# A change to a kernel

A Trainium2 kernel in Tile. Each change is traced through the code before it is run; then its result is given, and at the end why.

## The inputs

From the reference program:

~~~python
D_MODEL = 1024
BATCH = 1
SEQ = 512
DEPTH = 1
EPS = 1e-6
NEG_INF = -1e30
FORCE_SCORE = 1e4
N_BRANCH = 3
GMLP_WIDTH = 1024
GMLP_GROUPS = 4
GMLP_GROUP_DIM = GMLP_WIDTH // GMLP_GROUPS
GMLP_CHUNK = 128
NSA_HEADS = 16
NSA_KV_GROUPS = 4
NSA_HEAD_DIM = 64
NSA_HPG = NSA_HEADS // NSA_KV_GROUPS
NSA_Q_WIDTH = NSA_HEADS * NSA_HEAD_DIM
NSA_KV_WIDTH = NSA_KV_GROUPS * NSA_HEAD_DIM
CMP_BLOCK = 32
CMP_STRIDE = 16
CMP_HIDDEN = 256
SEL_BLOCK = 64
SEL_TOP_N = 16
WINDOW = 512
NSA_Q_CHUNK = 64
RNN_WIDTH = 1024
RNN_HEADS = 16
RNN_HEAD_DIM = RNN_WIDTH // RNN_HEADS
CONV_WIDTH = 4
LRU_C = 8.0
D_FF = -(-8 * D_MODEL // (3 * 256)) * 256
IN_SPLITS = (GMLP_WIDTH, GMLP_WIDTH, NSA_Q_WIDTH, 6 * NSA_KV_WIDTH, N_BRANCH * NSA_HEADS, RNN_WIDTH, RNN_WIDTH, N_BRANCH * D_MODEL)
D_IN = sum(IN_SPLITS)
kernel_name = "hybrid_gmlp_nsa_rglru_block"
~~~

The reference program's inputs, by name, type and shape:

~~~text
x: float32 [1, 512, 1024]
g_pre_mix: float32 [1, 1024]
g_post_mix: float32 [1, 1024]
g_pre_ffn: float32 [1, 1024]
g_post_ffn: float32 [1, 1024]
w_in: float32 [1, 1024, 9776]
gmlp_ln_g: float32 [1, 1024]
gmlp_ln_b: float32 [1, 1024]
gmlp_ws: float32 [1, 4, 128, 128]
gmlp_bs: float32 [1, 4, 128]
nsa_pe_k: float32 [1, 32, 64]
nsa_pe_v: float32 [1, 32, 64]
nsa_wk1: float32 [1, 2048, 256]
nsa_wk2: float32 [1, 256, 64]
nsa_wv1: float32 [1, 2048, 256]
nsa_wv2: float32 [1, 256, 64]
rnn_conv_w: float32 [1, 4, 1024]
rnn_conv_b: float32 [1, 1024]
rnn_wa: float32 [1, 16, 64, 64]
rnn_ba: float32 [1, 1024]
rnn_wx: float32 [1, 16, 64, 64]
rnn_bx: float32 [1, 1024]
rnn_lam: float32 [1, 1024]
w_br_a: float32 [1, 1024, 1024]
w_br_b: float32 [1, 1024, 1024]
w_br_c: float32 [1, 1024, 1024]
w_o: float32 [1, 1024, 1024]
w_ffn_in: float32 [1, 1024, 5632]
w_ffn_out: float32 [1, 2816, 1024]
~~~

## The kernel

This version passes the check below. Parts that the changes do not touch are left out, as marked.

~~~python
from contextlib import ExitStack
import concourse.bass as bass
import concourse.tile as tile
from concourse import mybir
from concourse._compat import with_exitstack
import concourse._compat as _compat
def _quiet(msg, *args, **kwargs):
    pass
_compat.warn_once_per_call_stack = _quiet
_compat.log.warn_once_per_call_stack = _quiet
try:
    import concourse.bass as _b
    _b.log.warn_once_per_call_stack = _quiet
except Exception:
    pass
F32 = mybir.dt.float32
F32R = mybir.dt.float32r
I32 = mybir.dt.int32
AF = mybir.ActivationFunctionType
OP = mybir.AluOpType
PSUM = bass.MemoryType.PSUM
S = 512
D = 1024
NK = 8
G = 4
NCMP = 31
NFF = 22
EPS = 1e-6
GELU_K = 0.044715
GELU_C = 0.7978845608028654
V_PRE, V_POST, V_PREF, V_POSTF, V_LNG, V_LNB = 0, 8, 16, 24, 32, 40
V_CW, V_CB, V_BA, V_BX, V_LAM = 48, 80, 88, 96, 104
NVEC = 112
T_XR, T_U, T_CMP, T_QKV, T_MG = 0, 16, 24, 28, 40
OUT_SHAPE = (S, D)
@with_exitstack
def hybrid_block(ctx: ExitStack, tc: tile.TileContext, A, out):
    nc = tc.nc
    V, SC, GP, PE, SY = nc.vector, nc.scalar, nc.gpsimd, nc.tensor, nc.sync
    const = ctx.enter_context(tc.tile_pool(name="const", bufs=1))
    mid = ctx.enter_context(tc.tile_pool(name="mid", bufs=1))
    stage = ctx.enter_context(tc.tile_pool(name="stage", bufs=2))
    merge = ctx.enter_context(tc.tile_pool(name="merge", bufs=1))
    wts = ctx.enter_context(tc.tile_pool(name="wts", bufs=2))
    big = ctx.enter_context(tc.tile_pool(name="big", bufs=1))
    phase = [None]
    TAGS = {"h": 4, "y": 4, "m": 2}
    PHASES = ({"slab": 3, "wab": 2, "vt": 2, "xc": 1, "tg": 2}, {"q": 2, "k": 1, "v": 1, "P": 2, "yb": 2, "mask": 1, "q32": 2, "tg": 1, "pc": 1},
              {"mo": 4, "x": 2, "gb": 1, "f": 1, "fx": 1})
    BANKS = [{"mm": 6, "tr": 2}, {"mm": 2, "sc": 2, "tr": 3, "o": 1}, {"mm": 6, "tr": 2}]
    psum = [None, None, None]
    def next_banks(i):
        if psum[0]:
            psum[0].__exit__(None, None, None)
        psum[0] = tc.tile_pool(name=f"psum{i}", bufs=1, space=PSUM, reuse_waits="tile")
        psum[1:] = psum[0].__enter__(), BANKS[i]
    def next_phase(i):
        if phase[0]:
            phase[0].__exit__(None, None, None)
        phase_pool.clear()
        phase[0] = tc.tile_pool(name=f"phase{i}", bufs=1, reuse_waits="tile")
        pool = phase[0].__enter__()
        for t in PHASES[i]:
            phase_pool[t] = (pool, PHASES[i][t])
    phase_pool = {}
    cnt = [0]
    def nm(s):
        cnt[0] += 1
        return f"{s}_{cnt[0]}"
    def slab(name, dt=F32, tag="slab", shape=(4, S)):
        pool, bufs = (merge if tag == "m" else big, TAGS[tag]) if tag in TAGS else phase_pool[tag]
        return pool.tile([128, *shape], dt, tag=tag, name=nm(name), bufs=bufs)
    def row(name, dt=F32, tag="row"):
        pool, bufs = phase_pool[tag] if tag in phase_pool else (mid, 6)
        return pool.tile([128, S], dt, tag=tag, name=nm(name), bufs=bufs)
    def bank(tag):
        return psum[1].tile([128, S], F32, tag=tag, name=nm(tag), bufs=psum[2][tag])
    class Pair:
        def __init__(self, name, dt=F32, tag="slab"):
            self.t = [slab(name, dt, tag) for _ in range(2)]
        def __getitem__(self, k):
            return self.t[k // 4][:, k % 4, :]
    def f32(ap):
        return ap.bitcast(F32)
    def split(src, hi, lo, lo_eng=None):
        res["hi"] = SC.activation(hi, src, AF.Copy)
        e = lo_eng or V
        if e is GP:
            GP.tensor_sub(lo, src, f32(hi))
        else:
            res["lo"] = V.tensor_sub(lo, src, f32(hi))
    res = {}
    wlist = []
    def w_in(*tiles):
        wlist.extend((A["w_in"][t], None) for t in tiles)
    def w_branch(i, j0=0, j1=8):
        for j in range(j0, j1):
            w_in(T_MG + 8 * i + j)
            wlist.append((A["w_br"][i, j], None))
    wlist += [(A["w_v"][i], None) for i in range(8)]
    w_in(T_CMP, *range(0, 8, 2), *range(1, 8, 2), *range(8, 16, 2), *range(9, 16, 2), T_CMP + 1)
    wlist.append((A["w_gate"], "gate"))
    w_in(T_CMP + 2, T_CMP + 3)
    w_in(T_MG + 16, T_MG + 17)
    for j in range(8):
        wlist.append((A["w_br"][2, j], None))
        if j < 6:
            w_in(T_MG + 18 + j)
    w_in(*range(T_U, T_U + 8), *range(T_QKV, T_QKV + 3))
    wlist += [(A["w_vp"][0, i], None) for i in range(2)]
    FILL = (3, 2, 3, 8)
    fill = []
    for j in range(8):
        fill += [(A["w_in"][T_MG + j], None), (A["w_br"][0, j], None)]
    for g in range(G):
        wlist += fill[:FILL[g]]
        fill = fill[FILL[g]:]
        if g < G - 1:
            w_in(*range(T_QKV + 3 * g + 3, T_QKV + 3 * g + 6))
        if g == 1:
            wlist += [(A["w_vp"][1, i], None) for i in range(2)]
    w_branch(1)
    wlist += [(A["w_o"][k], t) for k, t in enumerate(["h"] * 4 + ["f"] + ["m"] * 2 + [None])]
    HEAD, LAST, LASTV = 2, 2, 2
    WAIT, STEP = (5, 6, 7), (1, 1, 2)
    wlist += [(A["w_fi"][i], None if i < 2 else "h") for i in range(2 * HEAD)]
    wstop = [len(wlist)]
    NS = 9
    NP = NFF // 2 - NS
    wlist += [(A["w_fo"][i], "y" if i < 2 else None) for i in range(NP)]
    wfirst_half = len(wlist)
    wlist += [(A["w_fo"][NFF // 2 + i], "y" if NP - LAST <= i < NP - 2 else None) for i in range(NP)]
    wready = {}
    wnext = [0]
    wfirst = []
    def wload(upto):
        while wnext[0] < min(upto, wstop[0]):
            i = wnext[0]
            ap, tag = wlist[i]
            raw = stage.tile([128, 1024], F32, tag="raw", name=nm("raw"), bufs=2)
            parts = [slice(0, 512), slice(512, 1024)] if i == 0 else [slice(0, 1024)]
            for n, p in enumerate(parts):
                res["ld"] = (SC if i == n == 0 else SY).dma_start(raw[:, p], ap[:, p])
                if i == 0:
                    x_in(n + 1)
            if tag == "gate":
                hi = lo = wts.tile([128, 1024], F32R, tag="hi", name=nm("hi"), bufs=3)
                SC.activation(hi, raw, AF.Copy)
                r, h = (t.rearrange("p (k m) -> p k m", m=128)[:, :, 64:] for t in (raw, hi))
                V.tensor_sub(h, r, f32(h))
                wready[i] = (hi, lo)
                wnext[0] += 1
                continue
            if tag:
                u = slab("u", F32R, tag, (2, 1024))
                hi, lo = u[:, 0], u[:, 1]
            else:
                hi = wts.tile([128, 1024], F32R, tag="hi", name=nm("hi"), bufs=3)
                lo = wts.tile([128, 1024], F32R, tag="lo", name=nm("lo"), bufs=3)
            todo = [(raw[:, p], hi[:, p], lo[:, p], V) for p in parts]
            if i == 0:
                wfirst.extend(todo)
            else:
                split(*todo[0])
            wready[i] = (hi, lo)
            wnext[0] += 1
    wcur = [0]
    def unit():
        i = wcur[0]
        wcur[0] += 1
        wload(i + 3)
        return wready.pop(i)
    def passes(ps, hi, lo, xh, xl, m=128, n0=0, n1=S):
        t = 0
        for k in range(NK):
            for w, x in ((hi, xh), (hi, xl), (lo, xh)):
                res["mm"] = PE.matmul(ps[:m, n0:n1], w[:, k * 128:k * 128 + m], x[k][:, n0:n1], start=(t == 0),
                          stop=(t == 3 * NK - 1))
                t += 1
                if t % 6 == 0 and t < 3 * NK:
                    yield
    def half_passes(ps, hi, lo, i):
        t = 0
        n = slice(256 * i, 256 * i + 256)
        for k in range(NK):
            x = res["A"][i, k // 4]
            for w, l in ((hi, 0), (hi, 1), (lo, 0)):
                res["mm"] = PE.matmul(ps[:, n], w[:, k * 128:k * 128 + 128], x[:, l, k % 4, :], start=(t == 0),
                                      stop=(t == 3 * NK - 1))
                t += 1
                if t % 6 == 0 and t < 3 * NK:
                    yield
    def matrix(ps, xh, xl, m=128):
        hi, lo = unit()
        yield from passes(ps, hi, lo, xh, xl, m)
    next_phase(0)
    next_banks(0)
    def const0(shape, name):
        return phase_pool["slab"][0].tile(shape, F32, name=name, bufs=1)
    xt = Pair("xt", tag="m")
    def x_in(k):
        SY.dma_start(xt[k], A["xT"][:, k, :])
    x_in(0)
    vec = const0([128, NVEC], "vec")
    SY.dma_start(vec, A["vec"])
    wload(1)
    ones = const0([128, 128], "ones")
    V.memset(ones, 1.0)
    warm = const.tile([128, 1], F32, name="warm")
    V.memset(warm, 0.0)
    SC.activation(warm, warm, AF.Exp)
    ident = const.tile([128, 128], F32, name="ident")
    GP.memset(ident, 0.0)
    GP.affine_select(ident, ident, pattern=[[-1, 128]], compare_op=OP.not_equal, fill=1.0,
                     base=0, channel_multiplier=1)
    cmask = const.tile([128, 4, 32], F32, name="cmask")
    GP.memset(cmask, 0.0)
    GP.affine_select(cmask, cmask, pattern=[[128, 4], [-16, 32]], compare_op=OP.is_ge,
                     fill=-1e30, base=-31, channel_multiplier=1)
    V.memset(cmask[:, :, 31:32], -1e30)
    seen = const.tile([128, 1], F32, name="seen")
    GP.memset(seen, 1.0)
    GP.affine_select(seen, seen, pattern=[[0, 1]], compare_op=OP.is_ge, fill=0.0, base=-31,
                     channel_multiplier=1)
    eps = const.tile([128, 1], F32, name="eps")
    V.memset(eps, EPS)
    def rsqrt(dst, src, n, scale, eps):
        a = const.tile([128, 8], F32, tag="rs_a", name=nm("rs_a"), bufs=2)[:, :n]
        ib = const.tile([128, 8], I32, tag="rs_i", name=nm("rs_i"), bufs=2)[:, :n]
        t = const.tile([128, 8], F32, tag="rs_t", name=nm("rs_t"), bufs=2)[:, :n]
        V.tensor_scalar(a, src, scale, eps, op0=OP.mult, op1=OP.add)
        V.tensor_scalar(ib, a.bitcast(I32), 1, None, op0=OP.logical_shift_right)
        V.tensor_scalar(dst.bitcast(I32), ib, -1.0, float(0x5F3759DF), op0=OP.mult, op1=OP.add)
        for _ in range(3):
            V.tensor_mul(t, dst, dst)
            V.scalar_tensor_tensor(t, t, -0.5, a, op0=OP.mult, op1=OP.mult)
            V.scalar_tensor_tensor(dst, t, 1.5, dst, op0=OP.add, op1=OP.mult)
    def spread(ps, col):
        for c in range(4):
            PE.matmul(ps[:, c * 128:(c + 1) * 128], col[:, c:c + 1].to_broadcast([128, 128]), ident,
                      start=True, stop=True)
    pw = bank("mm")
    for _ in range(11):
# ... lines 244 to 246 left out
    def scaled(k):
        g = vec[:, V_PRE + k:V_PRE + k + 1]
        SC.activation(gh[k], xt[k], AF.Copy, scale=g)
        V.scalar_tensor_tensor(gl[k], xt[k], g, f32(gh[k]), op0=OP.mult, op1=OP.subtract)
# ... lines 251 to 266 left out
    ssx = const.tile([128, 4], F32, name="ssx")
    rstd = const.tile([128, 4], F32, name="rstd")
    rmul = const.tile([128, 3, 4], F32, name="rmul")
# ... lines 270 to 329 left out
    def gelu2(x, dst, c=None):
        s = row("gs")
        SC.activation(s, x, AF.Square, scale=GELU_K ** 0.5 if c is None else rmul[:, 0, c:c + 1])
        V.scalar_tensor_tensor(s, s, 1.0, x, op0=OP.add, op1=OP.mult)
        SC.activation(s, s, AF.Tanh, scale=GELU_C if c is None else rmul[:, 1, c:c + 1])
        V.scalar_tensor_tensor(dst, s, 1.0, x, op0=OP.add, op1=OP.mult)
    wab = {}
    def load_wab():
        raw = slab("wabr", shape=(NK, 2, 128))
# ... lines 339 to 353 left out
    def xr_tile(b, c):
# ... lines 355 to 360 left out
        def cw(w):
            return vec[:, V_CW + 8 * w + k:V_CW + 8 * w + k + 1]
# ... lines 363 to 366 left out
        X = [row("x0", F32R), row("x1", F32R)]
# ... lines 368 to 407 left out
    def rec_scan(b):
        r = rec[b]
        for c in range(4):
            k = 4 * b + c
            a, t, ti = (r[n][:, c, :] for n in ("R", "T", "TI"))
            V.scalar_tensor_tensor(t, a, 1.0, t, op0=OP.add, op1=OP.mult)
            V.tensor_mul(t, t, ti)
            yield
            V.tensor_tensor_scan(ti, a, t, 0.0, op0=OP.mult, op1=OP.add)
            yield
    def rg_tile(b, c):
        ps = bank("mm")
        yield from matrix(ps, hh, hl)
        gelu2(ps, rec[b]["GG"][:, c, :])
        rec[b]["gelu"] = c + 1
    def rec_out(b):
        yc["h", b], yc["l", b] = slab("ych", F32R, "y"), slab("ycl", F32R, "y")
        for c in range(4):
            while rec[b].get("gelu", 0) <= c:
                yield
            y = row("yc32")
            V.tensor_mul(y, rec[b]["TI"][:, c, :], rec[b]["GG"][:, c, :])
            split(y, yc["h", b][:, c, :], yc["l", b][:, c, :])
            yield
# ... lines 432 to 446 left out
    def v_half(f):
# ... lines 448 to 450 left out
        def product(c, i, kk, t, hi, lo):
            k = 2 * i + kk
            x, w = ((gh, hi), (gl, hi), (gh, lo))[t]
            res["mm"] = PE.matmul(b[c], x[k][:, c * 128:(c + 1) * 128], w[:, kk * 512:kk * 512 + 512],
                                  start=(k == 0 and t == 0), stop=(k == NK - 1 and t == 2))
        for i in range(4 - LASTV):
            hi, lo = unit()
            if f == 0:
# ... lines 459 to 464 left out
            for c in range(4):
# ... lines 466 to 468 left out
                yield
        us = [unit() for _ in range(LASTV)]
        for c in range(4):
            for i in range(LASTV):
                for kk in range(2):
                    for t in range(3):
                        product(c, 4 - LASTV + i, kk, t, *us[i])
                yield
            gelu2(b[c], gm["v"][c // 2][:, c % 2, f * 512:f * 512 + 512], c)
    def v_norm():
        st = const0([128, 4, 2, 6], "bnst")
        ag = const.tile([128, 4, 2], F32, name="bnag")
        sd = const.tile([128, 2, 4], F32, name="bnsd")
# ... lines 482 to 491 left out
        for c in range(4):
            v = gm["v"][c // 2][:, c % 2, :]
            V.tensor_scalar(v, v, sd[:, 0, c:c + 1], sd[:, 1, c:c + 1], op0=OP.mult, op1=OP.add)
            yield
    sums = tc.dram_tile([NS, 2, 128, 2, 512], F32, name="sums")
    def sums_prep(first):
        r = {}
        for _ in range(first):
            yield
        for s in range(NS + 1):
            if s:
                x = r[s - 1]
                with tc.issue_after(res["lo"].ins):
                    V.tensor_sub(x[:, 1, 0], x[:, 1, 1], x[:, 1, 0])
                V.tensor_add(x[:, 0, 0], x[:, 0, 0], x[:, 1, 0])
                V.tensor_tensor(x[:, :, 1], x[:, :, 1], x[:, 0:1, 0].to_broadcast([128, 2, 512]), op=OP.subtract)
                for i in range(2):
                    SY.dma_start(sums[s - 1, i], x[:, :, i])
            if s < NS:
                x = r[s] = slab("fo", shape=(2, 2, 512))
                for n in range(2):
                    with tc.issue_after(res["ld"].ins):
                        SY.dma_start(x[:, n].rearrange("p a n -> p (a n)"), A["w_fo"][n * (NFF // 2) + NFF // 2 - NS + s])
            yield
            yield
    ya = {}
    def u_tile(j):
# ... lines 519 to 530 left out
        cb = mid.tile([128, 1, 128], F32, tag="cb", name=nm("cb"), bufs=2)
# ... lines 532 to 541 left out
    gates = const.tile([128, 4, 64], F32, name="gates")
    kcb = const.tile([128, G, 64], F32, name="kcb")
    vch = const.tile([128, S], F32R, name="vch")
    vcl = const.tile([128, S], F32R, name="vcl")
# ... lines 546 to 566 left out
    def cmp_tile(i):
# ... lines 568 to 571 left out
        X = comp[kv][:, :, :, 1:33]
# ... lines 573 to 585 left out
    def compress(kv):
# ... lines 587 to 593 left out
        X = comp[kv]
# ... lines 595 to 611 left out
        pb = mid.tile([128, 2, 1], F32, tag="pb", name=nm("pb"), bufs=2)
# ... lines 613 to 651 left out
    at = {}
# ... lines 653 to 656 left out
    def behind(gen):
        for i, _ in enumerate(gen):
            if i == 2 and pending:
                pending.pop(0)()
            yield
    def q_tile(g, p):
        if p == 0:
            at[g] = dict(q=slab("q", F32R, "q"), q32=[None, None])
        Q = at[g]["q"]
# ... lines 666 to 676 left out
    def k_tile(g):
        K = slab("K", F32R, "k", (2, 2, S))
        at[g]["k"] = K
        ps = bank("mm")
        yield from behind(matrix(ps, hh, hl))
        for br in range(2):
            own, other = slice(64 * br, 64 * br + 64), slice(64 - 64 * br, 128 - 64 * br)
            SC.activation(K[own, 0, br, :], ps[own], AF.Copy)
            V.tensor_sub(K[own, 1, br, :], ps[own], f32(K[own, 0, br, :]))
            SY.dma_start(f32(K[other, :, br, :]), f32(K[own, :, br, :]))
        yield
    def v_pair(n):
        us = [unit() for _ in range(2)]
        bs = [bank("mm") for _ in range(2)]
        for c in range(4):
# ... lines 692 to 700 left out
            if c == 1:
                while n == 1 and 1 not in done:
                    yield
                VV = slab("V", F32R, "v", (4, 2, 2, 2, 64))
# ... lines 705 to 711 left out
    def cmp_probs(g):
# ... lines 713 to 720 left out
        P = at[g]["pc"] = row("pc", tag="pc").rearrange("p (a h n) -> p a h n", a=4, h=4)
        P3 = P.rearrange("p a h n -> p (a h) n")
        st = mid.tile([128, 2, 4, 4], F32, tag="pcst", name=nm("pcst"), bufs=2)
# ... lines 724 to 737 left out
    def late(g):
        return 3 if g < G - 1 else 2
    def cmp_values(g):
        P = at[g]["pc"]
# ... lines 742 to 744 left out
        PT = [row("pct", F32R) for _ in range(2)]
# ... lines 746 to 760 left out
    class Unit:
        po = {}
        def __init__(self, g, a, brs):
            self.g, self.a, self.brs, self.n = g, a, brs, 128 * (a + 1)
            self.blocks = [(br, kt) for br in brs for kt in range(a + 1)]
            self.last = (1, a)
            self.pt = {}
        def part(self, j, br):
            o = self.brs.index(br) * self.n
            return self.T[:, j, o:o + self.n]
        def scores(self, j):
            g, a, n, brs = self.g, self.a, self.n, self.brs
            w = len(brs)
            if j == 0:
                self.T = slab("P", tag="P")
                self.st = mid.tile([128, 3, 4, w], F32, tag="ast", name=nm("ast"), bufs=3)
# ... lines 777 to 788 left out
            if j == 3:
# ... lines 790 to 796 left out
                for b, br in enumerate(brs):
                    o = b * n
                    t = self.T[:, own:4, o:o + n]
                    V.tensor_tensor(t, t, st[:, 2, own:4, b:b + 1].to_broadcast([128, 4 - own, n]), op=OP.mult)
        def turn(self, br, kt):
            pt = bank("tr")
            for j in range(4):
                PE.transpose(pt[:, j * 128:(j + 1) * 128], self.part(j, br)[:, kt * 128:(kt + 1) * 128], ident)
            ph, pl = row("ph", F32R), row("pl", F32R)
            split(pt, ph, pl)
            self.pt[br, kt] = ph, pl
# ... lines 808 to 830 left out
    def mask_in():
        mask[0] = slab("mask", tag="mask", shape=(S,))
        GP.memset(mask[0], 0.0)
        GP.affine_select(mask[0][:, 384:], mask[0][:, 384:], pattern=[[-1, 128]], compare_op=OP.is_ge,
                         fill=-1e30, base=0, channel_multiplier=1)
    def attention(fills):
        slot = [0]
        LAG_T, LAG_V, LAG_C, LAG_K = 3, 3, 2, 3
        def steps(g, slots):
            units = [Unit(g, 0, (0, 1)), Unit(g, 1, (0, 1))] + [Unit(g, a, (br,)) for a in range(2, 4) for br in range(2)]
            SQ = [(n, j) for n in range(len(units)) for j in range(4)]
            TQ = [(n, b) for n, u in enumerate(units) for b in u.blocks]
            VQ = list(TQ)
# ... lines 844 to 847 left out
            while SQ or TQ or VQ:
# ... lines 849 to 852 left out
                while room > 0:
# ... lines 854 to 857 left out
                    elif TQ and sdone.get(TQ[0][0], 1e9) + LAG_T <= t and len(TQ) + 3 > len(VQ):
                        n, b = TQ.pop(0)
                        units[n].turn(*b)
                        tslot[n, b] = t
                        if b == units[n].blocks[-1]:
# ... lines 863 to 878 left out
        def cmp_step():
            wait[0] += 1
            if wait[0] % LAG_C == 0:
                next(compressed, None)
        def chain():
            for g in range(G):
                if g:
                    yield from cmp_probs(g)
                while g not in ready:
                    yield
                yield from cmp_values(g)
                cmp_done.add(g)
# ... lines 891 to 910 left out
    def yb_split():
        yb["h"], yb["l"] = Pair("ybh", F32R, "y"), Pair("ybl", F32R, "y")
        for k in range(NK):
            split(yb["y"][k], yb["h"][k], yb["l"][k])
        yield
    mg = {}
    def gate_part(b, j):
        ps = bank("mm")
        yield from matrix(ps, hh, hl)
        if b == "b":
            if j == 0:
                mg["t"] = slab("tg", tag="fx")
            t = mg["t"][:, j % 4, :]
        else:
            t = row("tg", tag="tg")
        mg[b, j] = t
        res["tanh"] = SC.activation(t, ps, AF.Tanh, scale=0.5)
    def branch_part(b, j, y):
        ps = bank("mm")
        yield from matrix(ps, y["h"], y["l"])
        if "m" not in mg:
            mg["m"] = Pair("merged", tag="m")
        t = mg.pop((b, j))
        m = mg["m"][j]
        if b == "c":
            V.scalar_tensor_tensor(m, t, 1.0, ps, op0=OP.add, op1=OP.mult)
        else:
            V.scalar_tensor_tensor(t, t, 1.0, ps, op0=OP.add, op1=OP.mult)
            V.tensor_add(m, m, t)
            if b == "b":
                if j == 0:
                    mg["h"], mg["l"] = Pair("mh", F32R, "mo"), Pair("ml", F32R, "mo")
                split(m, mg["h"][j], mg["l"][j])
    def rows_in():
        gb = slab("gb", tag="gb", shape=(2, D))
        res["gb"] = gb
        SC.dma_start(gb[:, 0], bass.AP(tensor=A["grow"].tensor, offset=A["grow"].offset, ap=[[0, 128], [1, D]]))
        SC.dma_start(gb[:, 1], bass.AP(tensor=A["grow"].tensor, offset=A["grow"].offset + D,
                                       ap=[[0, 128], [1, D]]))
        V.tensor_scalar(gb[:, 0], gb[:, 0], -0.25, None, op0=OP.mult)
        V.tensor_scalar(gb[:, 1], gb[:, 1], -0.5, None, op0=OP.mult)
        xs = [slab("xr", tag="x", shape=(2, D)) for _ in range(2)]
        for i in range(2):
            SC.dma_start(xs[i], A["x"][:, 2 * i:2 * i + 2, :])
        res["x"] = [xs[c // 2][:, c % 2, :] for c in range(4)]
        res["ss"] = const.tile([128, 4, 4], F32, name="ss")
        res["A"] = {(i, f): slab("A", F32R, "y", (2, 4, 256)) for i in range(2) for f in range(2)}
    WO = ((0, 1), (2,), (3,))
# ... lines 959 to 976 left out
    def root2(dst, src, n):
        t = const.tile([128, 3, 2], F32, tag="r2", name=nm("r2"), bufs=2)
        a, root, u = (t[:, i, :n] for i in range(3))
        SC.activation(root, src, AF.Sqrt, scale=1.0 / D, bias=eps)
        V.tensor_scalar(a, src, 1.0 / D, EPS, op0=OP.mult, op1=OP.add)
        V.reciprocal(dst, root)
        V.tensor_mul(u, dst, dst)
        V.tensor_mul(u, u, a)
        V.scalar_tensor_tensor(dst, u, -3.0, dst, op0=OP.add, op1=OP.mult)
    def wo_norm(n):
        b, ss, gb = res["wo", n], res["ss"], res["gb"]
        cs = WO[n]
        c0, m = cs[0], len(cs)
        q = slice(c0, c0 + m)
        y = {}
        for c in cs:
            for f in range(2):
                j = row("junk")
                SC.activation(j, b[c, f], AF.Square, scale=0.5, accum_out=ss[:, f, c:c + 1])
                y[c, f] = row("yg")
                V.tensor_mul(y[c, f], b[c, f], gb[:, 0, f * 512:f * 512 + 512])
        yield 1
        V.tensor_add(ss[:, 0, q], ss[:, 0, q], ss[:, 1, q])
# ... lines 1000 to 1016 left out
        F = res["F"]
        for c in cs:
            for f in range(2):
                x = row("xn")
                fs = slice(f * 512, f * 512 + 512)
                V.scalar_tensor_tensor(x, res["x"][c][:, fs], ss[:, 3, c:c + 1], gb[:, 1, fs],
                                       op0=OP.mult, op1=OP.mult)
                pt = bank("tr")
# ... lines 1025 to 1038 left out
    def token_sums():
        F = res["F"]
        spill()
        prep.load(HEAD)
        prep.load(HEAD + 1)
        V.tensor_sub(F[2], F[0], F[2])
        yield 1
# ... lines 1046 to 1049 left out
        for n, f in (("S3", 2), ("S2", 0), ("S1", 3), ("S4", 1)):
            res[n] = slab(n, F32R, "mo", (2, 4, 256))
            split(F[f], res[n][:, 0], res[n][:, 1])
            yield 1
        for step in prep.steps(HEAD):
            step()
            yield 1
    def spill():
        d = tc.dram_tile([4, 128, D], F32, name="x1")
        res["x1"] = d
        for c in range(4):
            SY.dma_start(d[c], res["x"][c])
    def unspill(c):
        if c == 0:
            xs = [slab("xr", tag="x", shape=(2, D)) for _ in range(2)]
            res["x"] = [xs[c // 2][:, c % 2, :] for c in range(4)]
        SY.dma_start(res["x"][c], res["x1"][c])
    ff = {"t": [], "all": []}
    def ffn_tile(j):
        if j % 4 == 0:
            ff["s"] = slab("f", tag=("m", "fx", "f", "x", "x", "y")[j // 4])
            ff["all"].append(ff["s"])
        ff["t"].append(ff["s"][:, j % 4, :])
        return ff["t"][j]
# ... lines 1074 to 1087 left out
    class Prep:
        def __init__(self):
            self.raw, self.g = {}, {}
            self.own = None
        def tiles(self):
            w = [[wts.tile([128, 1024], F32R, tag=t, name=nm(t), bufs=3) for t in ("hi", "lo")] for _ in range(3)]
# ... lines 1094 to 1105 left out
        def load(self, j):
            if j >= NFF:
                return
            if (j - HEAD) % 2:
                r = slab("raw2", tag="gb", shape=(2, 1024))
                r = [r[:, 0], r[:, 1]]
            else:
                r = [stage.tile([128, 1024], F32, tag="raw", name=nm("raw"), bufs=2) for _ in range(2)]
            for i in range(2):
                SY.dma_start(r[i], A["w_fi"][2 * j + i])
            self.raw[j] = r
        def steps(self, j):
            if j >= NFF:
                return []
            if self.own is None:
                self.tiles()
            g = self.own[(j - HEAD) % 2]
            r, T = self.raw[j], self.T
            B = {"B11": r[0][:, :512], "B21": r[0][:, 512:], "B12": r[1][:, :512], "B22": r[1][:, 512:]}
            def b_pair():
                split(r[0], *g["B11", "B21"])
            def t13():
                V.tensor_sub(T[:, 0], B["B11"], B["B12"])
                V.tensor_sub(T[:, 1], B["B22"], B["B12"])
            def t24():
                V.tensor_add(T[:, 2], B["B22"], T[:, 0])
                V.tensor_sub(T[:, 3], B["B21"], T[:, 2])
            def s13():
                split(T[:, 0:2, :].rearrange("p a n -> p (a n)"), *g["T1", "T3"])
            def s22():
                split(B["B22"], *g["B22"])
            def s24():
                split(T[:, 2:4, :].rearrange("p a n -> p (a n)"), *g["T2", "T4"])
# ... lines 1139 to 1141 left out
    PRODUCTS = {"P1": ("B11", (0, 0)), "P2": ("B21", (0, 1)), "P3": ("B22", "S4"), "P4": ("T4", (1, 1)),
# ... lines 1143 to 1150 left out
            first = p in ("P1", "P7", "P2")
            if first:
                d[p] = bank("mm")[:, :256]
            ps = d[{"P6": "P1", "P5": "P1", "P3": "P1", "P4": "P7"}.get(p, p)]
            for k in range(4):
                ks = slice(k * 128, k * 128 + 128)
                for t, (w, l) in enumerate(((hi, 0), (hi, 1), (lo, 0))):
                    res["mm"] = PE.matmul(ps, w[:, ks], x[:, l, k, :], start=(first and k == t == 0),
                                          stop=(k == 3 and t == 2), skip_group_check=not first)
        def rows(j):
            d = st[j]
            x, y = row("fx"), row("fy")
            d.update(a=x[:, :256], b=x[:, 256:], d=y[:, :256], f=ffn_tile(j))
        def keep(j, n):
            SC.activation(st[j][n], st[j]["P1"], AF.Copy)
        def step(j, name):
            if j < j0 or j >= j1:
                return
            d = st.setdefault(j, {})
            if name[0] == "P":
                product(j, name)
            if name == "P1":
                rows(j)
                keep(j, "a")
            elif name == "P6":
                keep(j, "b")
            elif name == "P5":
                keep(j, "d")
            elif name == "C11":
                V.tensor_add(d["a"], d["a"], d["P2"])
                SC.activation(d["a"], d["a"], AF.Silu)
            elif name == "C22":
                V.tensor_add(d["d"], d["d"], d["P7"])
            elif name == "C12":
                V.tensor_mul(d["f"][:, :256], d["a"], d["P1"])
            elif name == "C21":
                V.tensor_add(d["b"], d["b"], d["P7"])
                res["silu"] = SC.activation(d["b"], d["b"], AF.Silu)
                V.tensor_mul(d["f"][:, 256:], d["b"], d["d"])
        for j in range(j0, j1 + 1):
            if j < j1 - 1:
                todo = prep.steps(j + 1)
                prep.load(j + 2)
            elif j == j1 - 1:
                wstop[0] = wfirst_half
                todo = [lambda: None, lambda: wload(wnext[0] + 1), lambda: down_in(0), lambda: wload(wnext[0] + 1),
                        lambda: down_in(1)]
            else:
                todo = []
            def go():
                if todo:
                    todo.pop(0)()
            if j == j1:
                for name in ("P5", "C22", "P4", "C21"):
                    if name == "P4":
                        next(tail)
                    step(j - 1, name)
                next(tail)
                step(j - 1, "P3")
                step(j - 1, "C12")
                return
            step(j, "P2")
            step(j - 1, "P5")
            step(j, "P1")
            go()
            step(j - 1, "C22")
            step(j, "C11")
            go()
            step(j, "P7")
            go()
            step(j - 1, "P3")
            step(j - 1, "C12")
            go()
            step(j, "P6")
            go()
            step(j - 1, "P4")
            step(j - 1, "C21")
            go()
    def fpair(i):
        return ff["all"][i // 2][:, i % 2 * 2:i % 2 * 2 + 2, :].rearrange("p a n -> p (a n)")
    def down_in(i):
        if i >= NP:
            return
        u = slab("fs", F32R, ("m", "gb", "h", "h", "h")[i], (2, 2, S))
        split(fpair(i), *(u[:, l].rearrange("p a n -> p (a n)") for l in range(2)))
        for n, l in enumerate("hl"):
            ff.setdefault(l, []).extend(u[:, n, k, :] for k in range(2))
    def block(ps, c, i, hi, lo, start):
        q = slice(c * 128, (c + 1) * 128)
        for kk in range(2):
            k = 2 * i + kk
            ws = slice(kk * 512, kk * 512 + 512)
            for t, (x, w) in enumerate(((ff["h"], hi), (ff["h"], lo), (ff["l"], hi))):
                PE.matmul(ps, x[k][:, q], w[:, ws], start=(start and kk == t == 0),
                          stop=(kk == 1 and t == 2), skip_group_check=True)
    def down_first():
        b = res["b0"] = [bank("mm") for _ in range(4)]
        res["gf"] = [row("gf") for _ in range(2)]
        for i in range(2):
            SC.dma_start(res["gf"][i], bass.AP(tensor=A["grow"].tensor, offset=A["grow"].offset + 2 * D + 512 * i,
                                               ap=[[0, 128], [1, 512]]))
            V.tensor_scalar(res["gf"][i], res["gf"][i], -0.5, None, op0=OP.mult)
        res["y"] = Pair("yo", tag="y")
        for i in range(NP):
            hi, lo = unit()
            down_in(i + 2)
            for c in (range(4) if i < NP - 1 else (2, 3, 0, 1)):
                block(b[c], c, i, hi, lo, i == 0)
                yield
    class Seven:
        def __init__(self):
            self.keep = [slab("kS", tag="h", shape=(8, 256)) for _ in range(2)]
            self.w, self.x = {}, {}
            self.turn = 0
        def raw(self):
            tag = (None, "m", "y", "y")[self.turn % 4]
            self.turn += 1
            if tag:
                r = slab("raw3", tag=tag, shape=(2, 1024))
                return r[:, 0], r[:, 1]
            return [stage.tile([128, 1024], F32, tag="raw", name=nm("raw"), bufs=2) for _ in range(2)]
        def stream(self):
            return [wts.tile([128, 1024], F32R, tag=t, name=nm(t), bufs=3) for t in ("hi", "lo")]
        def prep_a(self, s):
            i = NP + s
            r0, r1 = self.raw()
            SY.dma_start(r0, A["w_fo"][i])
            SY.dma_start(r1.rearrange("p (a n) -> p a n", a=2), sums[s, 0])
            yield
            w1 = self.stream()
            split(r0, *w1)
            yield
            w2 = slab("w2", F32R, "mo", (2, 1024))
            w2 = w2[:, 0], w2[:, 1]
            split(r1, *w2)
            yield
            F, k = fpair(i), self.keep[s // 8][:, s % 8]
            V.tensor_sub(F[:, 256:512], F[:, :256], F[:, 256:512])
            V.tensor_sub(k, F[:, 768:], F[:, 256:512])
            yield
            u = slab("ua", F32R, "mo", (2, 1024))
            split(F[:, :768], u[:, 0, :768], u[:, 1, :768])
            split(k, u[:, 0, 768:], u[:, 1, 768:])
            for p, x, w, o in (("P1", 0, w1, 0), ("P7", 256, w2, 512), ("P2", 512, w1, 512), ("P6", 768, w2, 0)):
                self.x[s, p] = [u[:, l, x:x + 256] for l in range(2)]
                self.w[s, p] = [t[:, o:o + 512] for t in w]
            yield
        def prep_b(self, s):
            i = NP + s
            r0, r1 = self.raw()
            SY.dma_start(r0[:, 512:], A["w_fo"][NFF // 2 + i, :, 512:])
            SY.dma_start(r1.rearrange("p (a n) -> p a n", a=2), sums[s, 1])
            yield
            w1 = [t[:, :512] for t in self.stream()]
            split(r0[:, 512:], *w1)
            yield
            w2 = slab("w3", F32R, "mo", (2, 1024))
            w2 = w2[:, 0], w2[:, 1]
            split(r1, *w2)
            yield
            F, k = fpair(i), self.keep[s // 8][:, s % 8]
            V.tensor_add(F[:, 256:512], k, F[:, :256])
            V.tensor_sub(F[:, 512:768], F[:, 512:768], k)
            yield
            u = slab("ub", F32R, "mo", (2, 1024))
            split(F[:, 256:], u[:, 0, :768], u[:, 1, :768])
            for p, x, w, o in (("P5", 0, w2, 512), ("P3", 256, w1, 0), ("P4", 512, w2, 0)):
                self.x[s, p] = [u[:, l, x:x + 256] for l in range(2)]
                self.w[s, p] = [t[:, o:o + 512] for t in w]
            yield
        def product(self, s, p, ps, start):
            (xh, xl), (hi, lo) = self.x[s, p], self.w[s, p]
            for c in range(2):
                q = slice(c * 128, c * 128 + 128)
                for t, (x, w) in enumerate(((xh, hi), (xh, lo), (xl, hi))):
                    res["mm"] = PE.matmul(ps[c], x[:, q], w, start=(start and t == 0), stop=(t == 2),
                                          skip_group_check=True)
    def close_first(c, ps, add):
        ss = res["ss"]
        y = res["y"].t[0][:, c, :]
        V.tensor_add(y, ps, add)
        j = row("junk")
        SC.activation(j, y, AF.Square, accum_out=ss[:, 0, c:c + 1])
        V.tensor_mul(y, y, res["gf"][0])
        V.tensor_scalar(ss[:, 3, c:c + 1], ss[:, 0, c:c + 1], 1.0 / D, EPS, op0=OP.mult, op1=OP.add)
    def sweeps(sv):
        b = res["b0"]
        zu = slab("zu", tag="h")
        z, u3 = [zu[:, n, :] for n in range(2)], [zu[:, n + 2, :] for n in range(2)]
        for n in range(2):
            SC.activation(z[n], b[2 + n], AF.Copy)
        X2, X1, X3 = b[:2], [bank("mm") for _ in range(2)], [bank("tr") for _ in range(2)]
        X4 = [bank("mm") for _ in range(2)]
        steps = iter(())
        def go(n=9):
            for _ in range(n):
                next(steps, None)
        for s in range(NS):
            end = s >= NS - 2
            for p, X in (("P1", X1), ("P6", X3), ("P7", X4)) + (() if end else (("P2", X2),)):
                sv.product(s, p, X, s == 0 and p != "P2")
                go(2)
            go()
            if not end:
                steps = sv.prep_a(s + 2)
        for s in (NS - 2, NS - 1):
            sv.product(s, "P2", X2, False)
            steps = sv.prep_b(s - NS + 2)
            if s == NS - 2:
                p1, u2 = [[row("p1") for _ in range(2)] for _ in range(2)]
                for n in range(2):
                    SC.activation(p1[n], X1[n], AF.Copy)
                for n in range(2):
                    V.tensor_add(X3[n], X3[n], p1[n])
                for n in range(2):
                    SC.activation(u2[n], X3[n], AF.Copy)
                for n in range(2):
                    V.tensor_add(X4[n], X4[n], u2[n])
                for n in range(2):
                    SC.activation(u3[n], X4[n], AF.Copy)
            go()
        for n in range(2):
            close_first(n, X2[n], p1[n])
        X5 = [bank("mm") for _ in range(2)]
        for s in range(NS):
            for p, X in (("P5", X5), ("P3", X3), ("P4", X4)):
                sv.product(s, p, X, s == 0 and p == "P5")
                go(2)
                if s == NS - 1 and p == "P5":
                    p5 = [row("p5") for _ in range(2)]
                    for n in range(2):
                        SC.activation(p5[n], X5[n], AF.Copy)
                    for n in range(2):
                        V.tensor_add(X5[n], X5[n], u3[n])
                if s == NS - 1 and p == "P3":
                    for n in range(2):
                        V.tensor_add(X3[n], X3[n], p5[n])
            go()
            if s + 2 < NS:
                steps = sv.prep_b(s + 2)
            elif s + 2 == NS:
                wstop[0] = len(wlist)
        for n in range(2):
            close_first(2 + n, X4[n], z[n])
        res["b1"] = X3 + X5
    def down_last():
        b = res["b1"]
        def close(c):
            ss = res["ss"]
            y = res["y"].t[1][:, c, :]
            j = row("junk")
            SC.activation(j, b[c], AF.Square, accum_out=ss[:, 1, c:c + 1])
            V.tensor_mul(y, b[c], res["gf"][1])
            t = const.tile([128, 3], F32, tag="cl", name=nm("cl"), bufs=2)
            root, a, u = (t[:, i:i + 1] for i in range(3))
            r = ss[:, 2, c:c + 1]
            SC.activation(root, ss[:, 1, c:c + 1], AF.Sqrt, scale=1.0 / D, bias=ss[:, 3, c:c + 1])
            V.tensor_scalar(a, ss[:, 1, c:c + 1], 1.0 / D, ss[:, 3, c:c + 1], op0=OP.mult, op1=OP.add)
            V.reciprocal(r, root)
            V.scalar_tensor_tensor(u, r, a, r, op0=OP.mult, op1=OP.mult)
            V.scalar_tensor_tensor(r, u, -3.0, r, op0=OP.add, op1=OP.mult)
            cut = [(1, 0, 512), (0, 0, 512)] if c < 3 else [(1, 0, 512), (0, 0, 256), (0, 256, 512)]
            for n, (i, lo, hi) in enumerate(cut):
                y = res["y"].t[i][:, c, lo:hi]
                fs = slice(i * 512 + lo, i * 512 + hi)
                V.scalar_tensor_tensor(y, y, r, res["x"][c][:, fs], op0=OP.mult, op1=OP.add)
                (SC if n == 1 else SY).dma_start(out[c * 128:(c + 1) * 128, fs], y)
        for c in range(4):
            unspill(c)
        for i in range(NP - LAST):
            hi, lo = unit()
            for c in (2, 3, 0, 1):
                block(b[c], c, i, hi, lo, False)
                yield
        us = [unit() for _ in range(LAST)]
        for c in range(4):
            for i in range(LAST):
                block(b[c], c, NP - LAST + i, *us[i], False)
                yield
            close(c)
    def run(main, side=None, rate=1.0, keep=False):
        credit = 0.0
        late = []
        for m in main:
            for w in m:
                for x in late:
                    x[0] -= 1
                if late and late[0][0] <= 0:
                    if next(late[0][1], 0) == 0:
                        late.pop(0)
                if w:
                    late.append([w, m])
                    break
                credit += rate
                while side is not None and credit >= 1.0:
                    credit -= 1.0
                    if next(side, 0) == 0:
                        side = None
            credit += rate
        for _, m in late:
            for _ in m:
                pass
        if side is not None and not keep:
            for _ in side:
                pass
    def seq(*gens):
        for g in gens:
            for _ in g:
                yield 1
    def both(*gens):
        gens = list(gens)
        while gens:
            for g in list(gens):
                if next(g, 0) == 0:
                    gens.remove(g)
                else:
                    yield 1
    def rnn(b):
        return [t(b, c) for t in (xr_tile, rg_tile) for c in range(4)]
    def qkv(g):
        return [q_tile(g, 0), q_tile(g, 1), k_tile(g)] + ([v_pair(g // 2)] if g % 2 == 0 else [])
    def branch(b, y, j0=0, j1=8):
        r = []
        for j in range(j0, j1):
            r += [gate_part(b, j), branch_part(b, j, y)]
        return r
    run([v_half(0), v_half(1), cmp_tile(0)], seq(norm(), load_wab()))
    side = seq(softplus(), rec_batch(0), rec_batch(1), rec_scan(0), rec_out(0), rec_scan(1), rec_out(1))
    run(rnn(0) + rnn(1) + [cmp_tile(1), gate_tile(), cmp_tile(2), cmp_tile(3)], side, 0.3, True)
    run([compress(0), gate_part("c", 0), gate_part("c", 1)], side)
    yc["h"], yc["l"] = ([yc[n, k // 4][:, k % 4, :] for k in range(NK)] for n in "hl")
    ahead = [x for j in range(8) for x in [branch_part("c", j, yc)] + ([gate_part("c", j + 2)] if j < 6 else [])]
    prep_fo = sums_prep(1)
    def then(gen):
        yield from gen
        next(prep_fo, None)
    run([then(x) for x in ahead], seq(compress(1), gmlp_prep(), v_norm()))
    run([then(u_tile(j)) for j in range(8)])
    next_phase(1)
    next_banks(1)
    for tag in ("sc", "sc", "o"):
        bank(tag)
    mask_in()
    run(qkv(0))
    run([], seq(cmp_probs(0)))
    fill = [("a", x) for x in branch("a", ya)]
    fills = []
    for g in range(G):
        fills.append(fill[:FILL[g]])
        fill = fill[FILL[g]:]
        if g < G - 1:
            fills[g] += list(zip("qqkv", qkv(g + 1)))
    attention(fills)
    run([], yb_split())
    next_phase(2)
    next_banks(2)
    rows_in()
    run(branch("b", yb))
    with tc.issue_after(res["tanh"].ins):
        SC.activation(warm, warm, AF.Sqrt)
    run([wo_pass(0)])
    first, second = wo_norm(0), wo_norm(1)
    run([wo_pass(1)], first, 1.0, True)
    run([wo_pass(2)], both(first, second), 2.0)
    run([ffn_head(HEAD)], seq(wo_norm(2), token_sums()))
    first = down_first()
    ffn_fast(HEAD, NFF, first)
    with tc.issue_after(res["silu"].ins):
        SC.activation(warm, warm, AF.Sqrt)
    sv = Seven()
    run([first], seq(sv.prep_a(0), sv.prep_a(1)), 1.0)
    sweeps(sv)
    run([down_last()])
    phase[0].__exit__(None, None, None)
    psum[0].__exit__(None, None, None)
def _tiles(w):
    k, n = w.shape
    return w.reshape(k // 128, 128, n // 128, 128).transpose(2, 1, 0, 3)
def _cols(v):
    return v.reshape(-1, 128).T
def _layout(inp):
    import numpy as np
    f = {k: np.asarray(v) for k, v in inp.items()}
    f = {k: (v if k == "x" else v[0]) for k, v in f.items()}
    x = f["x"][0]
    a = {}
    a["x"] = x.reshape(4, 128, D).transpose(1, 0, 2)
    a["xT"] = x.T.reshape(NK, 128, S).transpose(1, 0, 2)
    a["vec"] = np.concatenate(
        [_cols(f[n]) for n in ("g_pre_mix", "g_post_mix", "g_pre_ffn", "g_post_ffn",
                               "gmlp_ln_g", "gmlp_ln_b")]
        + [_cols(f["rnn_conv_w"][w]) for w in range(4)]
        + [_cols(f[n]) for n in ("rnn_conv_b", "rnn_ba", "rnn_bx", "rnn_lam")], axis=1)
    w = f["w_in"]
    u, v, q, kv, ng, xr, rg, mgate = np.split(w, np.cumsum([1024, 1024, 1024, 1536, 48, 1024, 1024]), axis=1)
    kc, vc, ks, vs, kw, vw = np.split(kv, 6, axis=1)
    parts = []
    for c in range(8):
        parts += [xr[:, 128 * c:128 * c + 128], rg[:, 128 * c:128 * c + 128]]
    parts += [u, kc, vc]
    for g in range(G):
        s = slice(64 * g, 64 * g + 64)
        parts += [q[:, 256 * g:256 * g + 256], ks[:, s], kw[:, s]]
    parts.append(mgate)
    a["w_in"] = _tiles(np.concatenate(parts, axis=1)).reshape(-1, 128, 1024)
    vp = np.stack([vs.reshape(D, G, 64), vw.reshape(D, G, 64)], axis=2)
    a["w_vp"] = vp.reshape(2, 4, 128, 2, 256).transpose(3, 0, 2, 1, 4).reshape(2, 2, 128, 1024)
    a["w_v"] = v.reshape(4, 2, 128, 2, 512).transpose(3, 0, 2, 1, 4).reshape(8, 128, 1024)
    gate = np.zeros((D, 128), w.dtype)
    gate[:, :48] = gate[:, 64:112] = ng
    a["w_gate"] = _tiles(gate).reshape(128, 1024)
    a["w_br"] = np.stack([_tiles(f[n]) for n in ("w_br_a", "w_br_b", "w_br_c")]).reshape(3, 8, 128, 1024)
    a["w_o"] = f["w_o"].reshape(NK, 128, D)
    fi = _tiles(f["w_ffn_in"])
    a["w_fi"] = np.stack([fi[:NFF], fi[NFF:]], axis=1).reshape(2 * NFF, 128, 1024)
    a["w_fo"] = f["w_ffn_out"].reshape(11, 2, 128, 2, 512).transpose(3, 0, 2, 1, 4).reshape(22, 128, 1024)
    a["grow"] = np.stack([f[n] for n in ("g_post_mix", "g_pre_ffn", "g_post_ffn")])
    wab = np.zeros((128, 2, NK, 128), w.dtype)
    for i, n in enumerate(("rnn_wa", "rnn_wx")):
        for h in range(16):
            o = 64 * (h % 2)
            wab[o:o + 64, i, h // 2, o:o + 64] = f[n][h]
    a["wab"] = wab
    a["wsT"] = f["gmlp_ws"].transpose(2, 0, 1)
    a["bs"] = np.broadcast_to(f["gmlp_bs"][None], (128, G, 128))
    a["cw1"] = np.stack([f[n].reshape(16, 128, 256).transpose(1, 0, 2) for n in ("nsa_wk1", "nsa_wv1")])
    a["cw2"] = np.stack([f[n].reshape(2, 128, 64).transpose(1, 0, 2) for n in ("nsa_wk2", "nsa_wv2")])
    pes = []
    for n in ("nsa_pe_k", "nsa_pe_v"):
        pt = f[n].T
        pes.append(np.concatenate([pt, np.roll(pt, -1, axis=1)], axis=0))
    a["cpe"] = np.stack(pes)
    return {k: np.ascontiguousarray(v) for k, v in a.items()}
def kernel(**inputs):
    import numpy as _np
    import concourse.bacc as _bacc
    from concourse.bass_utils import run_bass_kernel_spmd as _run
    arrays = _layout(inputs)
    nc = _bacc.Bacc("TRN2", target_bir_lowering=False, num_devices=1)
    feed, aps = {}, {}
    for name, a in arrays.items():
        feed[f"in_{name}"] = a
        aps[name] = nc.dram_tensor(f"in_{name}", a.shape, mybir.dt.from_np(a.dtype), kind="ExternalInput").ap()
    out = nc.dram_tensor("out", (S, D), F32, kind="ExternalOutput").ap()
    with tile.TileContext(nc) as tc:
        hybrid_block(tc, aps, out)
    r = _run(nc, [feed], core_ids=[0])
    return r.results[0]["out"][None]
~~~

## The check

Each version is built for the chip and then run in the instruction-level simulator with its race detector on. The run must end, and the outputs must be finite and agree with the reference within bounds. A version can fail by a data race, a semaphore race, a deadlock, NaN or inf, wrong values, a read of memory that it has not written, or a refusal by the build. The simulator fills memory that was never written with NaN and refuses most reads of bytes that still belong to an earlier tile. Tile gives a tile its slot at its first write; tiles of one tag take their slots in the order in which the code first writes them, while other ready work may be reordered; a deadlock over slots is found when the kernel is built. The race detector takes semaphore waits and drains, with what follows from them, as order. Queue order serves between TensorE's matmuls and transposes, except in the row-tile case below; on another engine it does not order a compute instruction's write after an earlier compute instruction's read, whatever the distance. It also counts as data races, when nothing orders them, two engines on one PSUM bank and 32-partition quadrant, reads included; two matmuls from different row tiles of one tiling mode into one bank and quadrant; and two Pool instructions in which different Q7 cores both read or both write the same 16 partitions, the cores being counted from each operand's start partition. A wait on an engine's compute instruction covers its earlier compute instructions. Most reads of SBUF or PSUM bytes last written under another tensor's name are refused, padding included.

## Change 1, to the kernel above

~~~diff
--- before.py
+++ after.py
@@ -121,11 +121,11 @@
             wlist += [(A["w_vp"][1, i], None) for i in range(2)]
     w_branch(1)
     wlist += [(A["w_o"][k], t) for k, t in enumerate(["h"] * 4 + ["f"] + ["m"] * 2 + [None])]
-    HEAD, LAST, LASTV = 2, 2, 2
+    HEAD, LAST, LASTV = 2, 1, 2
     WAIT, STEP = (5, 6, 7), (1, 1, 2)
     wlist += [(A["w_fi"][i], None if i < 2 else "h") for i in range(2 * HEAD)]
     wstop = [len(wlist)]
-    NS = 9
+    NS = 10
     NP = NFF // 2 - NS
     wlist += [(A["w_fo"][i], "y" if i < 2 else None) for i in range(NP)]
     wfirst_half = len(wlist)
@@ -1480,7 +1480,7 @@
     run([compress(0), gate_part("c", 0), gate_part("c", 1)], side)
     yc["h"], yc["l"] = ([yc[n, k // 4][:, k % 4, :] for k in range(NK)] for n in "hl")
     ahead = [x for j in range(8) for x in [branch_part("c", j, yc)] + ([gate_part("c", j + 2)] if j < 6 else [])]
-    prep_fo = sums_prep(1)
+    prep_fo = sums_prep(0)
     def then(gen):
         yield from gen
         next(prep_fo, None)
~~~

### Trace

1. The hunks.
 - `HEAD, LAST, LASTV = 2, 1, 2`: LAST goes from 2 to 1. It touches one tag expression in `wlist`, and in `down_last` the count of `us` and the range `NP - LAST`.
 - `NS = 10`: NP becomes 11 - 10 = 1. It touches the lengths of the two `w_fo` runs in `wlist`, the DRAM tile `sums`, the `sums_prep` loop, `down_in`, `down_first`, `Seven` (`i = NP + s`, `keep`, the raw tag rotation) and `sweeps`.
 - `sums_prep(0)`: the generator starts one call earlier. It touches "slab" tiles in phase 0 and the SY queue.

2. Is `sums_prep` still driven to its end? Body s runs at call 2s+1 now that `first` is 0, so body 10 runs at call 21. The calls are 8 + 6 = 14 from `ahead` plus 8 from `u_tile`, which is 22. The last sum and its two stores are therefore emitted at call 21. The indices `n * 11 + 11 - 10 + s` run 1..10 and 12..21, and `sums[s - 1, i]` runs 0..9. It closes. The work beside it (`gmlp_prep`, `v_norm`, `compress`) is partly left out and is not guessed at.

3. Do weight units match? The first `w_fo` run has one entry, tag "y" (i = 0 < 2). The second has one entry, with test `0 <= 0 < -1` false, so tag None. `down_first` takes one `unit()`, `range(NP - LAST)` is empty in `down_last`, and `us` takes one. Two entries, two units. `wstop[0] = len(wlist)` is set at s = 8, before `down_last`. Matched.

4. Does `next(tail)` overrun `down_first`? With NP = 1 it yields four times, in order c = 2, 3, 0, 1, because `i < NP - 1` is false. The printed tail takes two, and `run([first], ...)` takes the rest. `block(..., i == 0)` has start True on each of the four banks. No fault there.

5. Indices in `Seven`: `fpair(NP + s)` runs `fpair(1)` to `fpair(10)`, that is `ff["all"][0]` to `ff["all"][5]`, in range for 22 tiles. `keep[s // 8][:, s % 8]` reaches [1][1] for s = 9, within two slabs of 8.

6. What does the moved boundary do to the lifetime of the tiles? `fpair(i)` is `ff["all"][i // 2]`, so pairs 0 and 1 both lie in `ff["all"][0]`, whose tag is the first of `("m", "fx", "f", "x", "x", "y")`, "m". With NP = 2 both pairs were consumed by `down_in(0)` and `down_in(1)`, which freed that slab before `Seven`. With NP = 1, `down_in(1)` returns at `if i >= NP`, and pair 1 belongs to s = 0. It is read by `prep_a(0)` and again, with in-place writes, by `prep_b(0)`, `split(F[:, 256:], ...)` being the last.

7. Who holds the tag "m"? `TAGS = {"h": 4, "y": 4, "m": 2}`: two slots. One holds `ff["all"][0]` until `prep_b(0)`. `down_in(0)` puts its `fs` slab in the other, tag `("m", "gb", ...)[0]`. Its halves are `ff["h"][0:2]` and `ff["l"][0:2]`, read by `block` in `down_first` and once more by `block(b[c], c, NP - LAST + i, ...)` with index 0 in `down_last`. So that slot is held to the end.

8. Who asks next? `raw()` takes `(None, "m", "y", "y")[self.turn % 4]`. `prep_a(0)` is turn 0, stage. `prep_a(1)` is turn 1: `slab("raw3", tag="m")`, first written by `SY.dma_start(r0, A["w_fo"][2])`. It needs one of the two slots of step 7. The `down_last` one is out of reach, since `down_last` accumulates into `res["b1"]` after every sweep product. Can the other be freed first by reordering `prep_b(0)` ahead?

9. `prep_b(0)` ends by writing `slab("ub", F32R, "mo", ...)`. Tiles of one tag are first written in code order, and `prep_a(1)` writes its own "mo" tile `w2` by `split(r1, *w2)` earlier in the code, r1 being half of that raw3. So ub waits for w2, w2 for the raw3 load, the load for the release of `ff["all"][0]`, and that release for the split into ub. The cycle is closed by printed lines, with no dependence on timing.

10. Remaining place: "y". One weight slab fewer and turns shifted by one in `prep_b`; ff slab 5 and the two `yo` tiles still leave one slot for raw3. No second fault is needed there.

11. Weighing: indices, counts and sums are consistent, but the "m" tag now has three overlapping lifetimes on two slots, on every schedule. The forecast is a slot deadlock, found when the kernel is built, at the raw3 tile of `prep_a(1)`.

Verdict before the run: it deadlocks (chance of passing: 4 in 100).

### Result

The version deadlocked.

~~~text
DeadlockException: Deadlock detected!
Tile xr_1478_10259 (needed by I-10261, InstDMACopy from kernel.py::1066) is waiting for a slot of tag 'x' of pool 'phase2' (bufs=2); all of that tag's slots are held by f_1282_8288, f_1309_8747.
Tile raw3_1360_9479 (needed by I-9480, InstDMACopy from kernel.py::1277) is waiting for a slot of tag 'm' of pool 'merge' (bufs=2); all of that tag's slots are held by f_1207_7078, fs_1343_9336.
Tile raw_1403_9782 (needed by I-9784, InstDMACopy from kernel.py::1277) is waiting for a slot of tag 'raw' of pool 'stage' (bufs=2); all of that tag's slots are held by raw_1382_9617, raw_1383_9618.
Tile raw3_1398_9741 (needed by I-9742, InstDMACopy from kernel.py::1277) is waiting for a slot of tag 'y' of pool 'big' (bufs=4); all of that tag's slots are held by f_1334_9202, raw3_1372_9535, raw3_1377_9576, raw3_1393_9700.
If the tiles on a line above must be live at the same time, raise bufs= for their tag or give some of them another tag.
  line 1595, in kernel: with tile.TileContext(nc) as tc:
~~~

## Trying a fix

Steps 6 to 9 found it: `raw3_1360_9479` of `prep_a(1)` waits on tag 'm', held by `f_1207_7078` and `fs_1343_9336`. Other waits follow. Those three need separate slots; with `NP` 1 the 'gb' slot that `down_in(1)` used is idle and can hold `fs`.

~~~diff
--- before.py
+++ after.py
@@ -1232,5 +1232,5 @@
         if i >= NP:
             return
-        u = slab("fs", F32R, ("m", "gb", "h", "h", "h")[i], (2, 2, S))
+        u = slab("fs", F32R, ("gb", "m", "h", "h", "h")[i], (2, 2, S))
         split(fpair(i), *(u[:, l].rearrange("p a n -> p (a n)") for l in range(2)))
         for n, l in enumerate("hl"):
~~~

Tag "m" then carries `ff["all"][0]` and one `raw3` at a time. The 'gb' slot has the same 2048 columns; its last `raw2`, for j = 21, is split during j = 20, before `down_in(0)`. On "y", the shifted turns peak at `f` slab 5, two `raw3` and the first `yo`, four slots. Space is unchanged. The 'x', 'raw' and 'y' lines should vanish. A hidden race in the left-out phase 0 parts, beside `sums_prep(0)`, is the main risk. Chance of passing: 87 in 100.

The patched version passed the check.

The run confirms that moving `fs` to "gb" ends the deadlock and that the other waits were downstream; the patched version was not run on a chip. The patch cures the fault and keeps all of change 1, giving up only the idle "gb" slot to the end. Tag "h", with two `kS` slabs and `zu` in four slots, looks like another home, untried; lines of `Prep.tiles` that may use that tag are left out. No run tested the `sums_prep(0)` hunk alone.

## Why change 1 failed

Rule, from the code and the check's slot order: where no other slot of the tag can come free, the work that frees a slot must not itself depend on the tile that waits for that slot, whether through data or through the first-write order of a tag. Here the order within "mo" puts the freeing split of `prep_b(0)` behind the waiting load.

With NP = 2, both pairs passed through `down_in`, which freed the "m" slab before `Seven`, and the second `fs` had "gb".

On a chip. The build stops while the instructions are being ordered, so no program exists and nothing reaches a chip.

The trace in hindsight. The forecast was right; steps 6 to 9 decided it.

Step 10 is false in "the two `yo` tiles still leave one slot for raw3". A slot is given at the first write, and the `yo` tiles are first written in `close_first` and `down_last`. The message shows "y" (bufs=4) held by one `f` slab and three `raw3` tiles, with no `yo` tile among them. Its conclusion that no separate "y" fault is needed stands: the patched version keeps the "y" turns and passes.

Step 2's 22 calls, last body at 21, recount correctly. The left-out neighbours it set aside are cleared only as far as the patched version's check goes.

To carry over. When a constant moves a boundary between two consumers of a shared slab, recheck which stage last reads each slab and whether a later tile of the same tag, with no slot left for it, is written before that read in code order. Count a tile as holding its slot from its first write, not from its `tile()` call.
